# A change to a kernel

A Trainium2 kernel in raw Bass. Each change is traced through the code before it is run; then its result is given, and at the end why.

## The inputs

From the reference program:

~~~python
D_MODEL = 1024
BATCH = 1
SEQ = 256
DEPTH = 1
GRID_W = 64
CTX_LEN = 256
D_MIX = D_MODEL
D_POOL = D_MIX // 2
POOL_WINDOWS = (2, 4, 8, 16)
POOL_GW = D_POOL // len(POOL_WINDOWS)
D_ATTN = D_MIX - D_POOL
NA_HEADS = 8
NA_HEAD_DIM = D_ATTN // NA_HEADS
NA_KH_MAX = 8
NA_KW = 16
D_IN = D_POOL + 3 * D_ATTN
PEER_HEADS = 8
PEER_NKEYS = 128
PEER_N_EXPERTS = PEER_NKEYS * PEER_NKEYS
PEER_TOPK = 16
PEER_DKEY = 256
PEER_TOKEN_BLOCK = 128
N_MOD = 6
EPS = 1e-6
HG_HEADS = 8
HG_DK = 128
HG_DV = 128
HG_WIDTH = HG_HEADS * HG_DK
HG_VWIDTH = HG_HEADS * HG_DV
HG_CHUNK = 64
NSA_HEADS = 16
NSA_KV = 4
NSA_GROUP = NSA_HEADS // NSA_KV
NSA_DH = 64
NSA_WIDTH = NSA_HEADS * NSA_DH
NSA_KVW = NSA_KV * NSA_DH
CMP_LEN = 32
CMP_STRIDE = 16
CMP_HIDDEN = 256
SEL_BLOCK = 64
SEL_TOPK = 16
WINDOW = 512
Q_BLOCK = 64
ROPE_THETA = 500000.0
ROPE_DIM = NSA_DH // 4
D_FF = 4 * D_MODEL
PLE_DIM = 256
NEG = -1e30
N_IN = int(sum(IN_SIZES))
_drawn_inputs = setup_inputs
def setup_inputs(seed=0):
    out = dict(first_inputs(seed))
    for name, value in second_inputs(seed + 1).items():
        if name != "x":
            out[name + "_2"] = value
    return out
def setup_inputs(seed=0):
    import zlib
    import numpy as np
    out = dict(_drawn_inputs(seed))
    spreads = {}
    factors = {'ada_b': 3.403, 'norm1_g': 3.552, 'na_rpb': 8.0, 'cmp_pe_k_2': 8.0, 'norm2_g': 3.219}
    for name, (base, spread) in spreads.items():
        noise = np.random.default_rng([zlib.crc32(name.encode()), seed]).standard_normal(out[name].shape)
        drawn = base * np.exp(spread * noise) if base else spread * noise
        out[name] = jnp.asarray(drawn.astype(out[name].dtype))
    for name, factor in factors.items():
        out[name] = (out[name] * factor).astype(out[name].dtype)
    return out
~~~

## The kernel

This version passes the check below. Parts that the changes do not touch are left out, as marked.

~~~python
from contextlib import ExitStack
import math
import numpy as np
import concourse.bass as bass
from concourse import mybir
P = 128
T = 256
TT = T // P
D = 1024
C = D // P
RING = 4
UNIT = 2048
# ... lines 13 to 17 left out
TOPK = 16
PEER_H = 8
# ... lines 20 to 24 left out
SLOTS = PEER_H * TOPK
GROUP = 2
# ... lines 27 to 43 left out
NSA_H = 16
NSA_G = 4
# ... lines 46 to 56 left out
LATE_GATE = {"gb": 0, "w_out2": 1, "mlp": 2, "ple_gate": 3}
# ... lines 58 to 62 left out
for _t in range(TT):
    for _name, _count in (("hq_hf", 8), ("hi_hg", 8), ("nsa", 8), ("vs_vw", 2), ("ga_cmp", 8),
                          ("branch_a", 4), ("gb", 4), ("branch_b", 4), ("w_out2", 4),
# ... lines 66 to 147 left out
def build(nc, weights, ada_weights, x, ctx_in, cols_in, rows_in, gnorm_in, const1, const2, rpb, pool_w, keys_in, experts,
          gate_w, pe_t, w2_in, p_t, out):
    with ExitStack() as stack:
# ... lines 151 to 261 left out
        cmp_h = a3.take(4, NSA_G * CMP).rearrange("p k (g n) -> p k g n", g=NSA_G)
        k_both = a3.take(2 * NSA_G, T)
        vsw = a3.take(2, 512)
        kcvc = a3.take(4, T)
        hi_first = a3.take(D)
        k_across = a3.take(HG_H, P)
        OWN = (a3.at, BUF_AT + 5 * UNIT)
        class Own:
            def __init__(self, t):
                a = Area(OWN[t])
                self.hqf = a.take(16, P)
                self.hq, self.hk = self.hqf[:, 0:8, :], self.hqf[:, 8:16, :]
                self.ya_t, self.yb_t, self.q_rot = self.hq, self.hq, self.hk
                self.hi = hi_first
                self.hg = a.take(D)
                self.gb = self.hg
                self.nq = a.take(8, P) if t else act_t[:, :, P:T]
                self.ksw = a.take(4, P)
                self.ga = a.take(D)
                self.gates = a.take(48)
                own_cmp = a.take(2, 16 * 32) if t else None
                later = a.at
                self.level_x = [a.take(HG_H, P), a.take(HG_H, P)]
                self.cum = a.take(HG_H, P)
                self.ad = a.take(HG_H, P)
                self.pack = a.take(HG_H, 32)
                self.end = a.at
                flat = lambda ap: ap.rearrange("p a b -> p (a b)")
                self.logf = self.level_x[0]
                self.o_nat = self.side = self.hat3 = flat(self.level_x[0])
                self.hat = flat(self.level_x[1])
                self.o_sq = self.ple = flat(self.cum)
                self.scratch = flat(self.ad)
                self.hid = flat(self.ad)[:, 0:512].rearrange("p (k n) -> p k n", k=2)
                a = Area(later)
                at = a.at
                self.n_p, self.n_pt = (2, 2) if t == 0 else (3, 4)
                self.at_p = a.take(self.n_p, 512)
                inner = Area(at)
                self.rope_tmp = inner.take(4, P)
                self.k_rot = inner.take(4, P)
                assert inner.at <= a.at
                self.n0, self.n1 = (0, 7) if t == 0 else (7, CMP)
                self.cols = NSA_G * (self.n1 - self.n0)
                self.cmp_in = own_cmp if t else a.take(2, 16 * 32)
                self.cmp_s = a.take(NSA_H * CMP)
                self.cmp_pt = self.cmp_rows = a.take(512)
                self.cmp_stat = a.take(4 * NSA_H)
                self.at_stat = a.take(3, 16)
                self.at_pt = (a if t == 0 else Area(OWN[0])).take(self.n_pt, 512)
                self.end = max(self.end, a.at)
        own_of = [Own(t) for t in range(TT)]
        assert own_of[0].end <= OWN[1] - D and own_of[1].end <= ARENA, (own_of[0].end, own_of[1].end)
        banks = stack.enter_context(nc.psum_tensor("bank", [P, 8 * 512], F32))
        psum = [banks[:, b * 512:b * 512 + 512] for b in range(8)]
        loaded = [sem(f"unit_loaded{s}") for s in range(RING)]
        passed = [sem(f"unit_passed{s}") for s in range(RING)]
        filled = [sem(f"bank_filled{b}") for b in range(8)]
        emptied = [sem(f"bank_emptied{b}") for b in range(8)]
        silu_zero = sem("silu_zero")
        idle_ready = sem("idle_ready")
        ada_loaded = [sem(f"ada_loaded{s}") for s in range(ADA_RING)]
        cols_loaded = sem("cols_loaded")
        c1_loaded = sem("c1_loaded")
        x_loaded = sem("x_loaded")
        ctx_loaded = sem("ctx_loaded")
        bias_loaded = sem("bias_loaded")
        bias_masked = sem("bias_masked")
        poolw_loaded = sem("poolw_loaded")
        stay_loaded = {k: sem(f"query_unit_loaded{k}") for k in STAY}
        keys_loaded = sem("keys_loaded")
        const2_loaded = sem("const2_loaded")
        row_loaded = sem("row_loaded")
# ... lines 335 to 383 left out
        gb_ready = sem("gb_ready")
# ... lines 385 to 387 left out
        JOB = {}
# ... lines 389 to 410 left out
        def attention_jobs(name, rounds, between=(), ring=MOST):
            for r in range(rounds + 1):
# ... lines 413 to 418 left out
                if r in between:
                    jobs((name, "between", r), 1, ring)
# ... lines 421 to 433 left out
        for g in range(SLOTS // GROUP):
# ... lines 435 to 444 left out
        GB_AT = ((1, 2), (1, 3, 5, 7))
        AT_ROUNDS = (NSA_G, NSA_H // 2)
        AT_FROM = (0, 2 * NSA_G)
        for t in range(TT):
# ... lines 449 to 469 left out
            attention_jobs(("at", t), AT_ROUNDS[t], (0,) * t + GB_AT[t], MOST if t else low)
            jobs(("at_sum", t), NSA_H // 2, LAST), jobs(("branch_b", t), 2, high)
# ... lines 472 to 482 left out
        JOB["late_gate", 0] = JOB[("at", 1), "between", 0]
# ... lines 484 to 494 left out
        def is_filled(eng, j):
            eng.wait_ge(filled[bank_of[j]], turn_of[j] + 1)
        def is_emptied(eng, j):
            eng.wait_ge(emptied[bank_of[j]], turn_of[j] + 1)
# ... lines 499 to 529 left out
        PAIRS = SLOTS // GROUP
        EARLY = 2
        def pairs_at(beat):
            return [g for g in range(EARLY, PAIRS) if g * LAST_BEAT // PAIRS == beat]
# ... lines 534 to 582 left out
        def _(pool):
# ... lines 584 to 605 left out
            for k in range(SLOTS):
# ... lines 607 to 632 left out
            for k in range(SLOTS):
# ... lines 634 to 637 left out
                elif k < N_BUF1:
                    last = TURN[k - 2]
                    pool.wait_ge(freed[last], len(range(last, SLOTS, N_BUF)))
# ... lines 641 to 647 left out
        def _(pe):
# ... lines 649 to 742 left out
            def attention(rounds, lag, scores, transposes, values, between=lambda r: None):
                for r in range(rounds + lag):
                    if r < rounds:
                        scores(r)
                    if lag == 2 and r >= 2:
                        values(r - 2)
                    if 0 < r <= rounds:
                        transposes(r - 1)
                    between(r)
                    if lag == 1 and r >= 1:
                        values(r - 1)
# ... lines 754 to 880 left out
            def between(r):
# ... lines 882 to 905 left out
            for r in range(N_NA // 2):
# ... lines 907 to 911 left out
                between(r)
# ... lines 913 to 985 left out
            for k in range(SLOTS):
                pe.wait_ge(diag_ready, k + 1)
                for half in range(2):
                    j = JOB["peer"] + half
                    last = mm(bank(j), diag[:, k % 4, :], bufs[k % N_BUF][:, D + half * 512:D + half * 512 + 512],
                              start=(k == 0), stop=(k == SLOTS - 1))
                    if half == 0:
                        pass_used_up(last)
                    if k == SLOTS - 1:
                        last.then_inc(filled[bank_of[j]], 1)
                if k < SLOTS - 1:
                    last.then_inc(freed[k % N_BUF], 1)
                if k % GROUP == GROUP - 1:
                    g = k // GROUP
# ... lines 1000 to 1008 left out
            pe.sem_inc(freed[(SLOTS - 1) % N_BUF], 1)
# ... lines 1010 to 1112 left out
            def second_block(t):
# ... lines 1114 to 1255 left out
                def at_scores(r):
# ... lines 1257 to 1261 left out
                        for par in range(2):
                            lo = par * DH
                            last = mm(bs[par][:, at:at + n], own.q_rot[lo:lo + DH, c, :],
                                      k_both[lo:lo + DH, branch * NSA_G + c // 2, 0:n], start=True, stop=True)
                            if (c, branch, at, n) == parts[-1]:
                                last.then_inc(filled[bank_of[js[par]]], 1)
                def at_transposes(r):
                    turn_items(name, r, lambda k: own.at_p[:, k % own.n_p, :],
                               lambda k: pe.wait_ge(at_norm, AT_FROM[t] + k + 1))
                def at_values(r):
                    cs = (r,) if t else (2 * r, 2 * r + 1)
                    for c in cs:
                        mm(open_job(JOB["at_sum", t] + c)[:, 0:P], vb4[:, c // 2, c % 2, :],
                           own.cmp_pt[:, (c // 2) * P:(c // 2) * P + P], start=True, stop=False, skip_group_check=True)
                    for par in range(2):
                        is_emptied(pe, JOB[name, "t", 2 * r + par])
                    for c in cs:
                        s, g = JOB["at_sum", t] + c, c // 2
                        for branch in range(2):
                            for tile in range(t + 1):
                                m = branch * 2 + tile if t else 2 * (c % 2) + branch
                                for par in range(2):
                                    lo = par * DH
                                    last = mm(bank(s)[lo:lo + DH, 0:P],
                                              vsw[:, branch, tile * 256 + g * DH:tile * 256 + g * DH + DH],
                                              own.at_pt[:, (2 * r + par) % own.n_pt, m * P:m * P + P],
                                              start=False, stop=(branch == 1 and tile == t), skip_group_check=True)
                        last.then_inc(filled[bank_of[s]], 1)
                def gb_pair(r):
                    if t and r == 0:
                        late_gate(0)
                    if r in GB_AT[t]:
                        j, i = JOB[name, "between", r], GB_AT[t].index(r)
                        if t:
                            token_unit(UNITS["gb", t] + i, open_job(j), 0, t).then_inc(filled[bank_of[j]], 1)
                        else:
                            unit_pair(token_unit, UNITS["gb", t] + 2 * i, j, t)
                attention(AT_ROUNDS[t], 1 + t, at_scores, at_transposes, at_values, gb_pair)
                all_emptied(JOB["at_sum", t], NSA_H // 2)
                tile_rows("branch_b", 4, t, lambda i: own.yb_t[:, i, :])
                if t:
                    late_gate(1)
                pe.wait_ge(merged_ready, MERGED_AT["mix", t])
                turn("m_t", t, own.ga)
                all_emptied(JOB["m_t", t], 2)
                tile_rows("w_out2", 4, t, of_act)
                tile_rows("ple", 1, t, lambda i: pt[:, i, now])
                if t == 0:
                    gain_row(2, "post_mlp")
                if t:
                    late_gate(2)
                pe.wait_ge(hat_ready, HAT_AT["v", t])
                turn("v_t", t, own.hat)
                all_emptied(JOB["v_t", t], 2)
                tile_mlp(t, own)
                if t:
                    late_gate(3)
                    pe.wait_ge(res_ready, RES_AT["mlp", t])
                    turn("h_t", t, res[:, t, :])
                    all_emptied(JOB["h_t", t], 2)
                    for k in range(4):
                        j = JOB["ple_gate", t] + k
                        token_unit(UNITS["ple_gate", t] + k, open_job(j), 0, t).then_inc(filled[bank_of[j]], 1)
            for t in range(TT):
                second_block(t)
        @block.scalar
        def _(act):
            fn = nc.scalar.activation
            def square(n, t, src, scratch):
                before = ROOT_AT[n, t] - 1
                act.wait_ge(root, before)
                fn(scratch, src, ACT.Square, accum_out=stat[:, n, 0, t:t + 1]).then_inc(squares, 1)
                act.wait_ge(squares, before + 1)
                fn(stat[:, n, 1, t:t + 1], stat[:, n, 0, t:t + 1], ACT.Sqrt, scale=1.0 / D, bias=eps[:, 0:1])\
                    .then_inc(root, 1)
# ... lines 1337 to 1342 left out
            def evacuate(j, dst, scale=1.0, func=ACT.Copy):
                is_filled(act, j)
                fn(dst, bank(j)[:, :], func, scale=scale).then_inc(emptied[bank_of[j]], 1)
# ... lines 1346 to 1375 left out
            for k in range(2):
                evacuate(JOB["w_in", 2 + k], flat2(qx_t[:, 2 * k:2 * k + 2, :]), scale=DH ** -0.5)
            evacuate_scaled("ctx_t", ctx_t, lambda c: scale_t[:, 1, c:c + 1], lambda c: mod[:, 0, c, 1:2])
            for k in range(2):
                evacuate(JOB["w_in", 4 + k], flat2(kx_t[:, 2 * k:2 * k + 2, :]))
                evacuate(JOB["w_in", 4 + k] + 1, flat2(kc_t[:, 2 * k:2 * k + 2, :]))
            for k in range(2):
                evacuate(JOB["w_in", 6 + k], flat2(vx[:, k]))
                evacuate(JOB["w_in", 6 + k] + 1, flat2(vc[:, k]))
            def take_between(r):
                if r < 2:
                    evacuate(JOB["w_in", r], flat2(px[:, r]))
                elif r == 2:
                    for k in range(2):
                        evacuate(JOB["pool"] + k, flat2(pooled_t[:, 2 * k:2 * k + 2, :]))
                elif r == 3:
# ... lines 1392 to 1398 left out
                    for k in range(2):
                        evacuate(JOB["gate1"] + k, gate_row[:, k * 512:k * 512 + 512])
# ... lines 1401 to 1478 left out
            for g in range(SLOTS // GROUP):
                some = range(g * GROUP, g * GROUP + GROUP)
                for c in chunk_at(0, g * GROUP):
                    act.wait_ge(soft_done, c + 1)
                parts = [some] if g < SLOTS // GROUP - 1 else [[k] for k in some]
# ... lines 1484 to 1500 left out
                if g == GATE2_AFTER + 2:
                    for k in range(2):
                        evacuate(JOB["gate2"] + k, gate_row2[:, k * 512:k * 512 + 512])
# ... lines 1504 to 1506 left out
            def pair_factors(g):
                at = slice(g * GROUP, g * GROUP + GROUP)
                for c in chunk_at(1, g * GROUP):
                    act.wait_ge(soft_done, c + 1)
                act.wait_ge(dots_ready, SLOTS + GROUP * (g + 1))
                fn(gelus[:, 1, at], dots[:, 1, at], ACT.Gelu).then_inc(gelu_ready, 1)
                act.wait_ge(gelu_ready, PAIRS + GROUP - 1 + g + 1)
                for k in range(g * GROUP, g * GROUP + GROUP):
                    fn(factors[:, 1, k:k + 1], gelus[:, 1, k:k + 1], ACT.Copy, scale=soft[:, 1, k:k + 1])\
                        .then_inc(factor_ready, 1)
            beats = [0]
            def beat(t, n=1):
                if t:
                    return
                for _ in range(n):
                    for g in pairs_at(beats[0]):
                        pair_factors(g)
                    beats[0] += 1
            def next_row(r):
                act.dma_start(row, rows_in[r:r + 1, :].broadcast_to([P, D])).then_inc(row_loaded, 16)
            def take_gain(r):
                for half in range(2):
                    evacuate(JOB["row", r] + half, row[:, half * 512:half * 512 + 512])
# ... lines 1530 to 1539 left out
            def take_sums(name, t, dst, func=ACT.Copy):
                for half in range(2):
                    evacuate(JOB[name, t] + half, dst[:, half * 512:half * 512 + 512], func=func)
# ... lines 1543 to 1560 left out
            def second_block(t):
                own, now = own_of[t], slice(t * P, t * P + P)
                if t == 0:
# ... lines 1564 to 1566 left out
                    for g in range(EARLY):
                        pair_factors(g)
                    beats[0] = EARLY
# ... lines 1570 to 1572 left out
                for k in range(4):
                    evacuate(JOB["hqf", t] + k, flat2(own.hqf[:, 4 * k:4 * k + 4, :]),
                             func=ACT.Silu if k < 2 else ACT.Sigmoid)
# ... lines 1576 to 1581 left out
                for k in range(4):
                    dst, func = (own.hi, ACT.Copy) if k < 2 else (own.hg, ACT.Silu)
                    evacuate(JOB["hi_hg", t] + k, dst[:, (k % 2) * 512:(k % 2) * 512 + 512], func=func)
# ... lines 1585 to 1625 left out
                fn(own.gates, bank(j)[:, 0:48], ACT.Sigmoid).then_inc(emptied[bank_of[j]], 1)
# ... lines 1627 to 1630 left out
                if t == 0:
                    for g in range(2):
                        evacuate(JOB["k_turned"] + g, flat2(own.hk[:, 4 * g:4 * g + 4, :]))
# ... lines 1634 to 1639 left out
                for kv in range(2):
                    evacuate(JOB["ga", t, kv], own.ga[:, kv * 512:kv * 512 + 512], func=ACT.Sigmoid)
                    if (t, kv) == (0, 1):
                        for g in range(2):
                            evacuate(JOB["state"] + g, flat2(k_across[:, 4 * g:4 * g + 4, :]))
# ... lines 1645 to 1649 left out
                evacuate(j, flat2(own.ya_t[:, 0:4, :]))
# ... lines 1651 to 1656 left out
                act.wait_ge(vb_zero, 2)
                for z in range(2):
                    half = slice(z * DH, z * DH + DH)
                    last = fn(kcmp_t[half, :, z, own.n0:own.n1],
                              bank(j)[half, 0:own.cols].rearrange("p (g n) -> p g n", g=NSA_G), ACT.Copy)
                last.then_inc(emptied[bank_of[j]], 1)
                is_filled(act, j + 1)
                vb5 = vb.rearrange("p (g i n) -> p g i n", g=NSA_G, i=2)
                for r in range(4):
                    last = fn(vb5[32 * r:32 * r + own.n1, :, r // 2, (r % 2) * DH:(r % 2) * DH + DH],
                              bank(j + 1)[0:own.n1, 0:NSA_G * DH].rearrange("p (g d) -> p g d", g=NSA_G), ACT.Copy)
                last.then_inc(emptied[bank_of[j + 1]], 1)
                beat(t)
                act.wait_ge(cmp_arg, t + 1)
                fn(own.cmp_s, own.cmp_s, ACT.Exp).then_inc(cmp_exp, 1)
                beat(t)
                beat(t, 2)
                evacuate(JOB["cmp_t", t], own.cmp_pt)
                beat(t)
                name = ("at", t)
                items, per = 2 * AT_ROUNDS[t], 2 if t else 4
                wide = 512 // per
                def at_exp(k):
                    j = JOB[name, "s", k]
                    act.wait_ge(at_neg, AT_FROM[t] + k + 1)
                    if k >= own.n_p:
                        is_filled(act, JOB[name, "t", k - own.n_p])
                    for m in range(per):
                        last = fn(own.at_p[:, k % own.n_p, m * wide:m * wide + wide], bank(j)[:, m * wide:m * wide + wide],
                                  ACT.Exp, bias=own.at_stat[:, k % 3, m:m + 1],
                                  accum_out=own.at_stat[:, k % 3, per + m:per + m + 1])
                    last.then_inc(emptied[bank_of[j]], 1)
                def at_copy(n):
                    j = JOB[name, "t", n]
                    is_filled(act, j)
                    if n >= own.n_pt:
                        is_filled(act, JOB["at_sum", t] + ((n - 4) // 2 if t else 2 * ((n - 2) // 2) + 1))
                    fn(own.at_pt[:, n % own.n_pt, :], bank(j)[:, :], ACT.Copy).then_inc(emptied[bank_of[j]], 1)
                def at_sum(c):
                    j = JOB["at_sum", t] + c
                    is_filled(act, j)
                    fn(own.yb_t[:, c, :], bank(j)[:, 0:P], ACT.Copy).then_inc(emptied[bank_of[j]], 1)
                for r in range(AT_ROUNDS[t] + 1 + t):
                    for k in (2 * r, 2 * r + 1):
                        if k < items:
                            at_exp(k)
                            beat(t, 2)
                    for n in (2 * r - 2, 2 * r - 1):
                        if 0 <= n < items:
                            at_copy(n)
                    if t and r == 0:
                        take_late_gate(0)
                    if r in GB_AT[t]:
                        i, j = GB_AT[t].index(r), JOB[name, "between", r]
                        if t:
                            is_filled(act, j)
                            fn(own.gb[:, i * 256:i * 256 + 256], bank(j)[:, 0:256], ACT.Copy).then_inc(emptied[bank_of[j]], 1)
                        else:
                            evacuate(j, own.gb[:, i * 512:i * 512 + 512], func=ACT.Sigmoid)
                    if t and r >= 2:
                        at_sum(r - 2)
                    if t == 0 and r >= 1:
                        at_sum(2 * r - 2)
                        at_sum(2 * r - 1)
                beat(t, 4)
                beat(t, 4)
                if t:
                    for k in GB_AT[t]:
                        is_emptied(act, JOB[name, "between", k])
                    fn(own.gb, own.gb, ACT.Sigmoid).then_inc(gb_ready, 1)
                    take_late_gate(1)
                take_turned("m_t", t)
                beat(t, 4)
                load_root()
                take_sums("w_out2", t, own.side)
                for half in range(2):
                    is_emptied(act, JOB["w_out2", t] + half)
                square(5, t, own.side, own.gb)
                act.wait_ge(res_ready, RES_AT["mix", t])
                square(6, t, res[:, t, :], own.gb)
                if t:
                    next_row(2)
                else:
                    take_gain(2)
                beat(t)
                take_turned("v_t", t, "pre_mlp")
                take_sums("ple", t, own.ple)
                if t:
                    take_late_gate(2)
                for k in range(MLP_N):
                    j = JOB["up", t] + k
                    is_filled(act, j)
                    if k >= 2:
                        act.wait_ge(hid_used, (MLP_N - 1) * t + k - 1)
                    fn(own.hid[:, k % 2, :], bank(j)[:, 0:256], ACT.Relu).then_inc(emptied[bank_of[j]], 1)
                    is_emptied(act, j)
                    fn(own.hid[:, k % 2, :], own.hid[:, k % 2, :], ACT.Square).then_inc(hid_ready, 1)
                    beat(t, 2)
                    if (t, k) == (0, MLP_N - 4):
                        act.wait_ge(freed1[ROW1_BUF], len(range(ROW1_BUF, SLOTS, N_BUF1)))
                        act.dma_start(row1, rows_in[0:1, :].broadcast_to([P, D])).then_inc(row1_loaded, 16)
                    if (t, k) == (0, MLP_N - 3):
                        first_norm(3, 1)
                    if (t, k) == (0, MLP_N - 2):
                        first_norm(4, 1)
                if t:
# ... lines 1763 to 1768 left out
                square(7, t, own.side, own.gb)
                if t:
# ... lines 1771 to 1776 left out
                    fn(last_gate, last_gate, ACT.Sigmoid).then_inc(gate_ready, 1)
                    act.wait_ge(merged_ready, MERGED_AT["ple", 0])
                    square(8, 0, first.ple, first.gb)
                    def last_square(k):
                        at = slice(k * 256, k * 256 + 256)
                        act.wait_ge(merged_ready, MERGED_AT["ple", t] + k)
                        fn(own.gb[:, at], own.ple[:, at], ACT.Square, accum_out=ostat[:, 0, k:k + 1]).then_inc(part_squares, 1)
                    for k in range(4):
                        j = JOB["ple_gate", t] + k
                        is_filled(act, j)
                        fn(own.side[:, k * 256:k * 256 + 256], bank(j)[:, 0:256], ACT.Sigmoid).then_inc(emptied[bank_of[j]], 1)
# ... lines 1788 to 1796 left out
            assert beats[0] == N_BEATS, beats[0]
        @block.vector
        def _(dve):
# ... lines 1800 to 1864 left out
            def evacuate(j, dst):
                is_filled(dve, j)
                v.tensor_copy(dst, bank(j)[:, :]).then_inc(emptied[bank_of[j]], 1)
# ... lines 1868 to 2048 left out
                                                ALU.mult, ALU.add))
                    v.tensor_copy(u32(expert[:, t, heads]), chosen[:, 2, few]).then_inc(expert_ready, 1)
                    v.tensor_tensor(shares(c), bests(c), bests(c)[:, :, 0:1].broadcast_to([P, n, TOPK]),
                                    ALU.subtract).then_inc(soft_ready, 1)
                else:
                    dve.wait_ge(soft_exp, c + 1)
                    link(v.tensor_reduce(soft_sum[:, 0, 0:n], shares(c), AX.X, ALU.add))
                    link(v.reciprocal(soft_sum[:, 1, 0:n], soft_sum[:, 0, 0:n]))
                    v.tensor_tensor(shares(c), shares(c), soft_sum[:, 1, 0:n].unsqueeze(2).broadcast_to([P, n, TOPK]),
                                    ALU.mult).then_inc(soft_done, 1)
            def of_heads(ap, c):
                t, h0, n = CHUNKS[c]
                return ap[:, t, h0 * TOPK:(h0 + n) * TOPK].rearrange("p (h k) -> p h k", h=n)
            bests = lambda c: of_heads(best, c)
            shares = lambda c: of_heads(soft, c)
            def dot(k):
                dve.wait_ge(gathered[k % N_BUF], 16 * (k // N_BUF + 1))
                key = bufs[k % N_BUF][:, 0:D]
                v.scalar_tensor_tensor(key, key, 1.0, x_nat_at(0), ALU.mult, ALU.mult,
                                       accum_out=dots[:, 0, k:k + 1]).then_inc(dots_ready, 1)
            def second_dot(k):
                dve.wait_ge(gathered1[k % N_BUF1], 16 * (k // N_BUF1 + 1))
                dve.wait_ge(dots_ready, SLOTS + k)
                key = bufs1[k % N_BUF1][:, 0:D]
                v.scalar_tensor_tensor(key, key, 1.0, x_nat_at(1), ALU.mult, ALU.mult,
                                       accum_out=dots[:, 1, k:k + 1]).then_inc(dots_ready, 1)
            def second_value(k):
                value, by = bufs1[k % N_BUF1][:, D:2 * D], factors[:, 1, k:k + 1]
                dve.wait_ge(factor_ready, SLOTS + k + 1)
                if k == 0:
                    dve.wait_ge(freed[SUMMED_IN], len(range(SUMMED_IN, SLOTS, N_BUF)))
                    last = v.tensor_scalar(summed, value, by, None, ALU.mult)
                else:
# ... lines 2082 to 2099 stand in the diff
            rank(0, RANK_STEPS)
            add_out(1)
            out_hat(1)
            h2_take(1)
            for c, step in ranks_after(-1):
                rank(c, step)
            for half in range(2):
                is_filled(dve, JOB["x_nat", 0] + half)
            for g in range(SLOTS // GROUP):
                for k in range(g * GROUP, g * GROUP + GROUP):
                    dot(k)
                for c, step in ranks_after(g):
                    rank(c, step)
            dve.wait_ge(dots_ready, SLOTS)
            for half in range(2):
                dve.sem_inc(emptied[bank_of[JOB["x_nat", 0] + half]], 1)
            for half in range(2):
                is_filled(dve, JOB["x_nat", 1] + half)
            def take_turned(name, t, scale=None):
                j = JOB[name, t] + 1
                is_filled(dve, j)
                if scale is None:
                    v.tensor_copy(act_t[:, 4:8, t * P:t * P + P], bank(j).rearrange("p (m n) -> p m n", m=4))\
                        .then_inc(emptied[bank_of[j]], 1)
                    return
                for m in range(4):
                    last = v.tensor_scalar(act_t[:, 4 + m, t * P:t * P + P], bank(j)[:, m * P:m * P + P],
                                           col(scale, 4 + m), None, ALU.mult)
                last.then_inc(emptied[bank_of[j]], 1)
            def times_branch(name, t, gate):
                for half in range(2):
                    j, at = JOB[name, t] + half, slice(half * 512, half * 512 + 512)
                    is_filled(dve, j)
# ... lines 2133 to 2160 left out
                    link(v.tensor_tensor(xv[:, :, 0, :], total[0], cv[:, :, 0, :], ALU.subtract))
                    v.tensor_tensor(xv[:, :, 0, :], xv[:, :, 0, :], total[1], ALU.add)
                    v.tensor_tensor(xv[:, :, 1, :], total[1], cv[:, :, 1, :], ALU.subtract).then_inc(level_arg, 1)
                else:
                    v.tensor_copy(xv[:, :, 0, :], cv[:, :, 0, :])
                    v.tensor_tensor(xv[:, :, 1, :], cv[:, :, 1, :], total[0], ALU.add).then_inc(level_arg, 1)
            def level_scale(own, t, n):
                half = 1 << n
                dve.wait_ge(level_exp, 8 * t + n + 1)
                if n == 7:
                    x, by = (k_across, own.hk) if t == 0 else (own.level_x[1], own.hq)
                    v.tensor_tensor(flat(x), flat(x), flat(by), ALU.mult).then_inc(level_ready, 1)
                    return
                xv = flat(own.level_x[n % 2]).rearrange("p (b z w) -> p b z w", z=2, w=half)
                kv_, qv = (flat(a).rearrange("p (b z w) -> p b z w", z=2, w=half) for a in (own.hk, own.hq))
                v.tensor_tensor(xv[:, :, 0, :], xv[:, :, 0, :], kv_[:, :, 0, :], ALU.mult)
                v.tensor_tensor(xv[:, :, 1, :], xv[:, :, 1, :], qv[:, :, 1, :], ALU.mult).then_inc(level_ready, 1)
            level_pack = const("level_pack").rearrange("p (l t) -> p l t", l=LEVELS).bitcast(I32)
            def level_take(own, t, n):
                j = JOB["level", t, n]
                mask = level_pack[:, n, :] if n < 7 else fold.bitcast(I32)
                if n:
                    is_emptied(dve, JOB["level", t, n - 1 if n < 7 else 4])
                is_filled(dve, j)
                v.copy_predicated(own.pack, mask.unsqueeze(1).broadcast_to([P, HG_H, 32]),
                                  bank(j)[:, 0:HG_H * 32].rearrange("p (h t) -> p h t", h=HG_H)).then_inc(emptied[bank_of[j]], 1)
            def early_dots(g):
                for k in range(g * GROUP, g * GROUP + GROUP):
                    second_dot(k)
            def first_norms(t):
                if t == 0:
                    for k in range(2):
                        is_emptied(dve, JOB["gate2"] + k)
# ... lines 2194 to 2201 stand in the diff
                        dve.sem_inc(emptied[bank_of[JOB["x_nat", 1] + half]], 1)
                    link(v.tensor_tensor(summed, summed, gate_row2, ALU.mult))
                    v.tensor_tensor(res[:, 1, :], res[:, 1, :], summed, ALU.add).then_inc(res_ready, 1)
                norm_gained(3, 0, t, res[:, t, :], res[:, t, :]).then_inc(res_ready, 1)
                if t == 0:
                    early_dots(1)
                hat_of(4, t, own_of[t].hat3)
            def add_positions(t):
                for kv in range(2):
                    dve.wait_ge(cmp_copied, 2 * t + kv + 1)
                    ci = own_of[t].cmp_in[:, kv, :].rearrange("p (l n) -> p l n", l=16)
                    v.tensor_tensor(ci, ci, pe_cols[:, kv, :].unsqueeze(2).broadcast_to([P, 16, 32]), ALU.add)\
                        .then_inc(cmp_in_ready, 1)
            def second_block(t):
                own, now = own_of[t], slice(t * P, t * P + P)
# ... lines 2217 to 2224 stand in the diff
                hq, hk = own.hq, own.hk
                for k in range(4):
                    is_emptied(dve, JOB["hqf", t] + k)
                if t:
                    take_turned("h_t", 0)
                link(v.tensor_scalar(flat(hq), flat(hq), P ** -0.5, None, ALU.mult))
                for h in range(HG_H):
                    last = v.tensor_scalar(hk[:, h, :], hk[:, h, :], lbt[:, 5, h:h + 1], lbt[:, 4, h:h + 1],
                                           ALU.mult, ALU.add)
                last.then_inc(hg_pre, 1)
                beat(t, 4)
                dve.wait_ge(hg_pre, t + 1)
                dve.wait_ge(hg_log, t + 1)
                link(v.tensor_scalar(flat(hk), flat(hk), -1.0, 1.0, ALU.mult, ALU.add))
                dve.wait_ge(const2_loaded, 6 * 16)
                beat(t, 2)
                for h in range(HG_H):
                    last = v.tensor_tensor_scan(own.cum[:, h, :], const("scan_keep")[:, 0:P], own.logf[:, h, :], 0.0,
                                                ALU.mult, ALU.add)
                link(last)
                v.memset(own.pack, 0.0)
                link(v.memset(own.ad, 0.0))
                beat(t, 2)
                for n in range(8):
                    level_exponent(own, t, n)
                    beat(t)
                    if n and n - 1 not in QUADRANTS:
                        level_take(own, t, n - 1)
                    beat(t)
                    level_scale(own, t, n)
                    beat(t)
                level_take(own, t, 7)
                if t:
# ... lines 2258 to 2278 left out
                evacuate(JOB["ya_t", t] + 1, flat(own.ya_t[:, 4:8, :]))
# ... lines 2280 to 2318 left out
                link(v.tensor_tensor(s3, s3, keep, ALU.mult))
                v.tensor_tensor(cmp_p.rearrange("p (h n) -> p h n", h=NSA_H)[:, :, 0:CMP], s3,
                                st[3].unsqueeze(2).broadcast_to(wide), ALU.mult).then_inc(cmp_ready, 1)
                beat(t, 2)
                for k in range(2):
                    is_emptied(dve, JOB["ga", t, k])
                times_branch("branch_a", t, own.ga)
                beat(t)
                name = ("at", t)
                width = P * (t + 1)
                items, per = 2 * AT_ROUNDS[t], 2 if t else 4
                heads_gate = own.gates[:, NSA_H:3 * NSA_H].rearrange("p (b g m r) -> p g r m b", b=2, g=NSA_G, m=2)
                def at_max(k):
                    j = JOB[name, "s", k]
                    is_filled(dve, j)
                    b = bank(j).rearrange("p (s w) -> p s w", s=per)
                    last_keys = b[:, :, 512 // per - P:512 // per]
                    link(v.tensor_tensor(last_keys, last_keys, const("causal").unsqueeze(1).broadcast_to([P, per, P]), ALU.add))
                    v.tensor_reduce(own.at_stat[:, k % 3, 0:per], b, AX.X, ALU.max, negate=True).then_inc(at_neg, 1)
                def at_normalise(k):
                    is_emptied(dve, JOB[name, "s", k])
                    st = own.at_stat[:, k % 3, :]
                    link(v.reciprocal(st[:, 2 * per:3 * per], st[:, per:2 * per]))
                    if t:
                        link(v.tensor_tensor(st[:, 6:8], st[:, 4:6], own.gates[:, NSA_H + k::NSA_H], ALU.mult))
                        for m in range(2):
                            pv = own.at_p[:, k % own.n_p, m * width:m * width + width]
                            last = v.tensor_scalar(pv, pv, st[:, 6 + m:7 + m], None, ALU.mult)
                    else:
                        two = lambda ap: ap.rearrange("p (m b) -> p m b", m=2)
                        link(v.tensor_tensor(two(st[:, 12:16]), two(st[:, 8:12]), heads_gate[:, k // 2, k % 2], ALU.mult))
                        pv = own.at_p[:, k % own.n_p, :].rearrange("p (s w) -> p s w", s=per)
                        last = v.tensor_tensor(pv, pv, st[:, 12:16].unsqueeze(2).broadcast_to([P, per, P]), ALU.mult)
# ... lines 2352 to 2360 stand in the diff
                    dve.wait_ge(gb_ready, 1)
                else:
                    for k in GB_AT[t]:
                        is_emptied(dve, JOB[name, "between", k])
                beat(t, 4)
                times_branch("branch_b", t, own.gb)
                for k in range(2):
                    is_emptied(dve, JOB["branch_b", t] + k)
                v.tensor_tensor(own.ga, own.ga, own.gb, ALU.add).then_inc(merged_ready, 1)
                take_turned("m_t", t)
                beat(t, 4)
                add_normed(5, t, own.side, 1, own.hat)
                hat_of(6, t, own.hat)
                beat(t)
                take_turned("v_t", t, "pre_mlp")
                beat(t, 2 * MLP_N)
                if t == 0:
                    first_norms(1)
                    take_turned("u_t", 1, "pre_mix")
                add_normed(7, t, own.side, 2, own.hat)
                if t == 0:
                    return
                take_turned("h_t", t)
                first = own_of[0]
                for k in range(2):
                    is_emptied(dve, JOB["ple", 0] + k)
                dve.wait_ge(gate_ready, 1)
                v.tensor_tensor(first.ple, first.ple, first.side, ALU.mult).then_inc(merged_ready, 1)
                add_normed(8, 0, first.ple, 3, first.hat)
                for k in range(2):
                    is_emptied(dve, JOB["ple", t] + k)
                for k in range(4):
                    at = slice(k * 256, k * 256 + 256)
                    is_emptied(dve, JOB["ple_gate", t] + k)
                    v.tensor_tensor(own.ple[:, at], own.ple[:, at], own.side[:, at], ALU.mult).then_inc(merged_ready, 1)
                dve.wait_ge(part_squares, 3)
                link(v.tensor_reduce(ostat[:, 1, 0:1], ostat[:, 0, 0:3], AX.X, ALU.add))
                v.tensor_scalar(ostat[:, 1, 1:2], ostat[:, 1, 0:1], 1.0 / D, EPS, ALU.mult, ALU.add).then_inc(rest_ready, 1)
                inverse = inverse_root(8, t)
                for k in range(2):
                    at = slice(k * 512, k * 512 + 512)
# ... lines 2402 to 2405 left out
            assert beats[0] == N_BEATS, beats[0]
# ... lines 2407 to 2417 left out
def kernel(**inputs):
# ... lines 2419 to 2428 left out
    at = {"hq": 0, "hf": 1024, "hi": 2048, "hg": 3072, "nq": 4096, "kc": 5120, "vc": 5376, "ks": 5632,
          "vs": 5888, "kw": 6144, "vw": 6400, "gate": 6656, "ga": 6704, "gb": 7728}
# ... lines 2431 to 2440 left out
    block = {
# ... lines 2442 to 2444 left out
        "ga_cmp": [unit for pair in zip(column_units(part("ga", 1024)), compress_units(a["cmp_wk1_2"][0])
                                        + compress_units(a["cmp_wv1_2"][0])) for unit in pair], "gb": column_units(part("gb", 1024)),
# ... lines 2447 to 2493 left out
~~~

## The check

Each version is built for the chip and then run in the instruction-level simulator with its race detector on. The run must end, and the outputs must be finite and agree with the reference within bounds. A version can fail by a data race, a semaphore race, a deadlock, NaN or inf, wrong values, a read of memory that it has not written, or a refusal by the build. The simulator fills memory that was never written with NaN and refuses most reads of bytes that still belong to an earlier tile. The race detector takes semaphore waits and drains, with what follows from them, as order. Queue order serves between TensorE's matmuls and transposes, except in the row-tile case below; on another engine it does not order a compute instruction's write after an earlier compute instruction's read, whatever the distance. It also counts as data races, when nothing orders them, two engines on one PSUM bank and 32-partition quadrant, reads included; two matmuls from different row tiles of one tiling mode into one bank and quadrant; and two Pool instructions in which different Q7 cores both read or both write the same 16 partitions, the cores being counted from each operand's start partition. A wait on an engine's compute instruction covers its earlier compute instructions. Most reads of SBUF or PSUM bytes last written under another tensor's name are refused, padding included.

## Change 1, to the kernel above

~~~diff
--- before.py
+++ after.py
@@ -2082,18 +2082,21 @@
                     dve.wait_ge(freed1[(k - 1) % N_BUF1], (k - 1) // N_BUF1 + 1)
                     last = v.scalar_tensor_tensor(summed, value, by, summed, ALU.mult, ALU.add)
                 last.then_inc(freed1[k % N_BUF1], 1)
-            def pair_share(g):
+            def pair_dots(g):
                 for k in range(g * GROUP, g * GROUP + GROUP):
                     second_dot(k)
-                    if g:
-                        second_value(k - GROUP)
+            def pair_values(g):
+                for k in range(g * GROUP, g * GROUP + GROUP):
+                    second_value(k)
             beats = [0]
             def beat(t, n=1):
                 if t:
                     return
                 for _ in range(n):
                     for g in pairs_at(beats[0]):
-                        pair_share(g)
+                        pair_dots(g)
+                    for g in pairs_at(beats[0] - 1):
+                        pair_values(g)
                     beats[0] += 1
             for step in range(RANK_STEPS):
                 rank(0, step)
@@ -2194,8 +2197,6 @@
                     add_peer()
                     early_dots(0)
                 else:
-                    for k in range(SLOTS - GROUP, SLOTS):
-                        second_value(k)
                     dve.wait_ge(freed1[(SLOTS - 1) % N_BUF1], len(range((SLOTS - 1) % N_BUF1, SLOTS, N_BUF1)))
                     dve.wait_ge(dots_ready, 2 * SLOTS)
                     for half in range(2):
@@ -2217,8 +2218,8 @@
                 if t == 0:
                     first_norms(0)
                     beats[0] = EARLY
-                    for k in range(GROUP * (EARLY - 1)):
-                        second_value(k)
+                    for g in range(EARLY):
+                        pair_values(g)
                     beat(t)
                     take_turned("u_t", t, "pre_mix")
                 beat(t, 9)
@@ -2352,9 +2353,10 @@
                     last.then_inc(at_norm, 1)
                 at_max(0)
                 for k in range(items):
-                    beat(t, 2)
+                    beat(t)
                     if k + 1 < items:
                         at_max(k + 1)
+                    beat(t)
                     at_normalise(k)
                 beat(t, 4)
                 if t:
~~~

### Trace

1. The diff, hunk by hunk.
   - Hunk 1: `pair_share(g)`, which interleaved `second_dot(k)` with `second_value(k - GROUP)`, becomes `pair_dots(g)` and `pair_values(g)`. `beat` now runs the dots of `pairs_at(beats[0])`, then the values of `pairs_at(beats[0] - 1)`. Touched: `dots_ready`, `factor_ready`, `freed1`, `gathered1`, `summed`, `bufs1`.
   - Hunk 2: `first_norms(1)` loses its tail loop `second_value(k)` for k = 126, 127.
   - Hunk 3: the values before the first beat go from k = 0, 1 to pairs 0 and 1, so k = 0..3.
   - Hunk 4: in the VectorE attention loop `beat(t, 2)` is split: one beat before `at_max(k + 1)`, one between it and `at_normalise(k)`.

2. Hunk 1, coverage. Does every pair get its values exactly once, in order? `PAIRS` is 64 and `EARLY` is 2. `pairs_at` partitions g = 2..63 by `g * LAST_BEAT // PAIRS`, and each beat now takes the values of the previous beat's pairs. The first beat has index 2 and looks at `pairs_at(1)`, which is empty if `LAST_BEAT` is at least 64; that constant is left out. The printed beats reach far above 64: 2 + 1 + 9 + 4 + 2 + 2 + 24 brings the index to 44 before the left-out part, and the attention, tail and MLP beats follow. So a `LAST_BEAT` above 64, with at most one pair per beat, is likely.

3. Hunk 2, the tail. Does pair 63 get its values before `first_norms(1)`? ScalarE at `(t, k) == (0, MLP_N - 3)` calls `first_norm(3, 1)` with four beats still to go. `first_norms(1)` on VectorE formerly took the values of pair 63, which need `factor_ready` from ScalarE's beat for that pair. If `first_norm(3, 1)` waits for `res_ready`, the passing code must put pair 63 before those last four beats. Its values then fall on a beat VectorE still runs. The body of `first_norm` is left out, but the wait on `freed1[...]` in `first_norms(1)` is kept, and nothing printed speaks against coverage.

4. Hunk 3. Values k = 2, 3 need `factor_ready` at SLOTS + 4, raised by `pair_factors(1)`. ScalarE runs `for g in range(EARLY): pair_factors(g)` before its first beat. Its dots come from `early_dots(0)` and `early_dots(1)`, both inside `first_norms(0)`, which VectorE issues first. Closed by those calls.

5. Data order in hunk 1. `summed` is updated in place; `second_value(k)` waits `freed1[(k - 1) % N_BUF1]` at `(k - 1) // N_BUF1 + 1`, which is the completion of the previous update. The order of k is kept. `bufs1[...][:, D:2 * D]` becomes readable through `gathered1`, waited on by the earlier `second_dot(k)` on the same engine, and `dots_ready` still chains the dots. No new unordered access appears here.

6. Hunk 4 moves waits against each other, so the three engines are followed for t = 0. Let B be the beat index at loop start; `items` is 8, `AT_ROUNDS[0]` is 4 and `lag` is 1. VectorE in trip k now issues beat B+2k, `at_max(k + 1)`, beat B+2k+1, `at_normalise(k)`. ScalarE issues `at_exp(k)`, then beats B+2k and B+2k+1. After both k of a round come `at_copy(2r - 2)` and `at_copy(2r - 1)`.

7. Trip k = 0: beat B, `at_max(1)`, beat B+1, `at_normalise(0)`. Score 1 belongs to round 0, already issued by TensorE. ScalarE's `at_exp(0)` needs only `at_max(0)`. Closes.

8. Trip k = 1: `at_max(2)` needs `scores(1)`. TensorE gets there after round 0, which has no transposes, no values, and no `gb_pair` work since `GB_AT[0]` is (1, 2). Subject to the bank turns in the left-out job table, this closes.

9. Trip k = 3: VectorE issues beat B+6, then `at_max(4)`, which does `is_filled(dve, j)` on score job 4. That job is in `scores(2)`. In `attention`, `scores(2)` comes after the whole iteration r = 1: `scores(1)`, `transposes(0)`, `between(1)`, `values(0)`. `at_values(0)` waits with `is_emptied(pe, JOB[name, "t", 2 * r + par])`, hence for jobs t 0 and t 1.

10. Who empties t 0 and t 1? ScalarE's `at_copy(0)` and `at_copy(1)`, in its round r = 1. Before them in its queue stand `at_exp(2)`, beats B+4 and B+5, `at_exp(3)`, beats B+6 and B+7. The Trainium skill says the ScalarE queue is strict FIFO, so `at_copy(0)` cannot pass beat B+7.

11. What does ScalarE's beat B+7 wait for? If a pair g falls on it, `pair_factors(g)` does `act.wait_ge(dots_ready, SLOTS + GROUP * (g + 1))`. The dots of that pair are issued by VectorE's own beat B+7, which now stands after `at_max(4)`. VectorE is also strict FIFO. The ring is: VectorE `at_max(4)` waits for TensorE `scores(2)`; TensorE waits for ScalarE `at_copy`; ScalarE waits for VectorE's dots of beat B+7.

12. Could the old order have had it? Before, both beats B+6 and B+7 preceded `at_max(4)`, so the dots were issued and ScalarE got through to `at_copy`. The line that broke the ring was the position of `beat(t, 2)`. Could anything else raise `dots_ready` that high? Only `second_dot` in order. Not closed.

13. The same at trip k = 5: `at_max(6)` needs `scores(3)`, behind `values(1)`, behind `at_copy(3)`, behind ScalarE's beat B+11, whose dots stand after `at_max(6)` on VectorE. At k = 7 there is no `at_max(8)`, so no ring.

14. Does a pair fall on B+7 or B+11? 62 pairs are spread over roughly B+60 beats: B is at least 44 + 2 + 1 = 47, and after it come 16 + 4 + 4 + 4 + 1 + `2 * MLP_N`. If `MLP_N` is 16 (4096 columns in pieces of 256), a pair comes about every 1.6 to 1.8 beats. Gaps are then one or two beats, so either index carries a pair with better than even odds, and both being empty is unlikely. `LAST_BEAT` is left out, so it is not certain.

15. The one-beat lag elsewhere: VectorE at beat b+1 needs ScalarE past beat b. In the attention loop beat B+2k+1 needs ScalarE past `at_exp(k)`, which needs `at_max(k)` and, from k = 2, the transpose of k - 2 after `at_normalise(k - 2)`. Both precede it on VectorE. Closes here.

16. Weighing. Data, values and coverage look sound. The fault is the wait ring at `at_max(4)` or `at_max(6)`, fixed by issue order alone, with no dependence on timing once a pair sits on beat B+7 or B+11. The forecast is a deadlock; a pass would require both beats to be empty.

Verdict before the run: it deadlocks (chance of passing: 14 in 100).

### Result

The version deadlocked.

~~~text
DeadlockException: Deadlock detected!
simulate(): machine quiescent with 16 timeline(s) still parked — deadlock:
  core 0 I-10113: parked on SemWait { wait: SyncWait { sync_type: semaphore, id: 113, ant_name: Some("bank_filled5"), wait_mode: sem_ge_imm, wait_value: Some(23), wait_reg: None }, receive_overhead_ns: 7 }
  core 0 I-1053: parked on SemWait { wait: SyncWait { sync_type: semaphore, id: 187, ant_name: Some("second_freed6"), wait_mode: sem_ge_imm, wait_value: Some(11), wait_reg: None }, receive_overhead_ns: 8 }
  core 0 I-10950: parked on SemWait { wait: SyncWait { sync_type: semaphore, id: 105, ant_name: Some("unit_passed1"), wait_mode: sem_ge_reg, wait_value: None, wait_reg: Some("SP_SP___fori_106_i_snap_109") }, receive_overhead_ns: 0 }
  core 0 I-3699: parked on SemWait { wait: SyncWait { sync_type: semaphore, id: 118, ant_name: Some("bank_emptied2"), wait_mode: sem_ge_imm, wait_value: Some(37), wait_reg: None }, receive_overhead_ns: 12 }
  core 0 I-7364: parked on SemWait { wait: SyncWait { sync_type: semaphore, id: 189, ant_name: Some("dots_ready"), wait_mode: sem_ge_imm, wait_value: Some(206), wait_reg: None }, receive_overhead_ns: 8 }
[cut]
~~~

## Trying a fix

Steps 11 and 13 found it: `dots_ready` at 206 is `pair_factors(38)`, as 128 + 2 * 39; the parked bank waits likely belong to that ring. Apart from SP in a register name, the cut message names no engines. Only odd trips' `at_max(k + 1)` opens a new round, so their second beat must precede it.

~~~diff
--- before.py
+++ after.py
@@ -2354,8 +2354,8 @@
                 at_max(0)
                 for k in range(items):
-                    beat(t)
+                    beat(t, 1 + k % 2)
                     if k + 1 < items:
                         at_max(k + 1)
-                    beat(t)
+                    beat(t, 1 - k % 2)
                     at_normalise(k)
                 beat(t, 4)
~~~

Odd trips issue both beats' dots before the next round's maximum, so ScalarE reaches `at_copy`. Even trips keep the split: their `at_max(k + 1)` reads a score of the round TensorE has already issued. Each trip still has two beats. The remaining risk is the one-beat lag of the values: a ring in left-out lines, or pair 63 without a later beat. Both look unlikely, so a pass is expected. Chance of passing: 85 in 100.

The patched version passed the check.

The run confirms that the wait ring is gone and that values, tail and races hold in the check; the patched version was not run on a chip. It cures the fault, and gives up the split in the odd trips. That the second beat must precede `at_max(k + 1)` in every odd trip is too wide: by step 8, subject to left-out bank turns, trip 1 closes without it, and trip 7 issues no `at_max`. No run tested the even trips' split or the value lag alone.

## Why change 1 failed

What decides is which round a score belongs to. `attention` issues a round's scores only after the previous round's body, so a wait that opens a round also waits for that body's copies and for whatever ScalarE queued before them. Before the change, `beat(t, 2)` had issued both beats' dots by then. The rule comes from the code's waits and the strict FIFO of ScalarE and VectorE. A chip would hang too: the waits can never be met.

The trace in hindsight. The forecast of a deadlock was right. Steps 9 to 11 decided it, with step 13 as the second site; they hold.

Step 14 rested on the left-out `LAST_BEAT` and a supposed `MLP_N`; the deadlock shows that a pair, 38, did meet a ring. Whether it sat on beat B+7 or B+11 is not settled. Step 3 leaned on the unseen `first_norm` and step 8 on unseen bank turns. The patched version's pass, which keeps the one-beat lag and the removed tail loop, supports the coverage that steps 2 and 3 argued and the lag that step 15 followed.

To carry over. When work that another engine waits for is moved behind a wait in a FIFO queue, follow that wait back through every engine's issue order to see whether it depends on the moved work; with spread-out work, try each trip that may carry it.
